# A change to a kernel

A Trainium2 kernel in Tile. Each change is traced through the code before it is run; then its result is given, and at the end why.

## The inputs

From the reference program:

~~~python
D_MODEL = 1024
BATCH = 1
SEQ = 512
DEPTH = 2
HEAD_DIM = 64
N_DIFF_HEADS = 6
DIFF_QK_DIM = HEAD_DIM // 2
N_GQA_HEADS = 6
N_GQA_KV_HEADS = 2
GQA_GROUP = N_GQA_HEADS // N_GQA_KV_HEADS
N_MEM_HEADS = 4
N_MEM = 256
GRID_W = 64
Q_BLOCK = 128
ROPE_THETA = 10000.0
NORM_EPS = 1e-6
DIFF_W = N_DIFF_HEADS * HEAD_DIM
GQA_W = N_GQA_HEADS * HEAD_DIM
GQA_KV_W = N_GQA_KV_HEADS * HEAD_DIM
MEM_W = N_MEM_HEADS * HEAD_DIM
D_MIX = DIFF_W + GQA_W + MEM_W
IN_SIZES = [DIFF_W, DIFF_W, DIFF_W, DIFF_W, GQA_W, GQA_KV_W, GQA_KV_W, GQA_W, MEM_W, MEM_W]
D_IN = sum(IN_SIZES)
IN_OFFSETS = [int(v) for v in np.cumsum(IN_SIZES)[:-1]]
N_MIXERS = 4
D_FF = 2816
EPS = 1e-6
S5_GROUP = 16
S5_GROUPS = D_MODEL // S5_GROUP
S5_STATE = 64
DT_MIN = 1e-3
DT_MAX = 1e-1
CONV_W = 31
GM_CHUNK = 128
GM_E = 2 * D_MODEL
GM_HEADS = 8
AT_HEADS = D_MODEL // HEAD_DIM
PATTERNS = ((128, 1), (512, 4), (2048, 16))
N_PATTERNS = len(PATTERNS)
BLOCK = 128
NUM_BUCKETS = 32
MAX_DISTANCE = 2048
def setup_inputs(seed=0):
    out = dict(first_inputs(seed))
    for name, value in second_inputs(seed + 1).items():
        if name != "x":
            out[name + "_2"] = value
    return out
def setup_inputs(seed=0):
    import zlib
    import numpy as np
    out = dict(_drawn_inputs(seed))
    spreads = {}
    factors = {'gqa_q_norm': 8.0,
     'gqa_k_norm': 8.0,
     'mem_norm': 8.0,
     's5_a_re_2': 200.0,
     's5_b_glu_2': 24.809,
     'cv_b_in_2': 8.0,
     'cv_dw_b_2': 6.848,
     'cv_ln_b_2': 8.0,
     'cv_b_out_2': 7.793,
     'diff_lambda': 4.411,
     'diff_subln': 8.0,
     's5_a_im_2': 38.928,
     's5_log_dt_2': 41.472,
     's5_b_re_2': 54.216,
     's5_b_im_2': 53.84,
     's5_c_re_2': 53.992,
     's5_c_im_2': 53.744}
    for name, (base, spread) in spreads.items():
        noise = np.random.default_rng([zlib.crc32(name.encode()), seed]).standard_normal(out[name].shape)
        drawn = base * np.exp(spread * noise) if base else spread * noise
        out[name] = __import__('jax').numpy.asarray(drawn.astype(out[name].dtype))
    for name, factor in factors.items():
        out[name] = (out[name] * factor).astype(out[name].dtype)
    return out
~~~

## The kernel

This version passes the check below. Parts that the changes do not touch are left out, as marked.

~~~python
import math
from contextlib import ExitStack
import concourse.bass as bass
import concourse.tile as tile
from concourse import mybir
from concourse.masks import make_identity
F32 = mybir.dt.float32
F32R = mybir.dt.float32r
I32 = mybir.dt.int32
AF = mybir.ActivationFunctionType
ALU = mybir.AluOpType
AX = mybir.AxisListType
P = 128
D = 1024
T = 4
# ... lines 16 to 54 left out
class Kern:
    def __init__(self, ctx, tc, aps):
        self.tc, self.nc, self.a = tc, tc.nc, aps
        nc = self.nc
        self.pool = ctx.enter_context(tc.tile_pool(name="sb", bufs=1))
        self.psp = ctx.enter_context(tc.tile_pool(name="ps", bufs=1, space=bass.MemoryType.PSUM))
        self.dram = ctx.enter_context(tc.tile_pool(name="dr", bufs=1, space=bass.MemoryType.DRAM))
        self.cnt = 0
        self.ident = self.sb([P, P], F32, "ident", 1)
# ... lines 64 to 74 left out
    def sb(self, shape, dt, tag, bufs):
        return self.pool.tile(shape, dt, tag=tag, bufs=bufs, name=self.name())
    def u4(self, shape, dt=F32):
        return self.sb(shape, dt, "u4", 10)
    def u8(self, shape, dt=F32):
        return self.sb(shape, dt, "u8", 6)
    def s2(self, shape, dt=F32):
        return self.sb(shape, dt, "s2", 5)
    def st(self, n):
        return self.sb([P, n], F32, "st", 24)
    def ps(self, tag, shape=None):
        bufs = {"big": 2, "pj": 1, "av": 1, "tp": 2}[tag]
        shape = shape or ([P, 2, 512] if tag == "big" else [P, 512])
        return self.psp.tile(shape, F32, tag=tag, bufs=bufs, name=self.name())
    def pjav(self):
        self.flip ^= 1
        return self.ps("pj" if self.flip else "av")
    def act(self, k):
        return (self.act0 if k < 4 else self.act1)[:, k % 4]
# ... lines 94 to 96 left out
        for k0, nk in _groups(kt, n):
            c = nk * n
            o = off + P * k0 * n
            raw = self.sb([P, 1024], F32, "raw", 2)
# ... lines 101 to 112 left out
    def splith(self, h, l, src):
        nc = self.nc
        nc.scalar.activation(h, src, AF.Copy)
        nc.vector.tensor_tensor(out=l, in0=src, in1=h.bitcast(F32), op=ALU.subtract)
# ... lines 117 to 133 left out
    def prenorm(self, xt, g, dest, t):
        nc = self.nc
        xn = self.u4([P, D])
        ss = self.st(1)
        nc.scalar.activation(xn, xt, AF.Square, accum_out=ss)
# ... lines 139 to 143 left out
    def to_parts(self, src, dst):
        nc = self.nc
        tp = self.ps("tp", [P, 4, P])
# ... lines 147 to 153 left out
    def chain(self, t, y0, ss0, ps1, gpost, mul, nxt, bias=None):
# ... lines 155 to 158 left out
        src = ps1
        if bias is not None:
            src = t1
            nc.vector.tensor_tensor(out=t1, in0=ps1, in1=bias[:, 512:1024], op=ALU.add)
        nc.scalar.activation(junk, src, AF.Square, accum_out=ss1)
# ... lines 164 to 172 left out
    def half0(self, ps, gpost, bias=None):
        nc = self.nc
        y0 = self.s2([P, 512])
        ss0 = self.st(1)
        src = ps
        if bias is not None:
            nc.vector.tensor_tensor(out=y0, in0=ps, in1=bias[:, 0:512], op=ALU.add)
            src = y0
        junk = y0 if bias is None else self.u4([P, 512])
        nc.scalar.activation(junk, src, AF.Square, accum_out=ss0)
        nc.vector.tensor_tensor(out=y0, in0=src, in1=gpost[:, 0:512], op=ALU.mult)
        return y0, ss0
    def gpost_tile(self, row):
        g = self.sb([P, D], F32, "gb", 1)
        self.nc.sync.dma_start(out=g, in_=self.a["gv"][row:row + 1, :].partition_broadcast(P))
        return g
    def out_proj(self, key0, key1, lhs, gpost, mul, nxt, bias=None):
        ws = list(self.load(key0))
        ys = []
        for t in range(T):
            ps = self.pjav()
            for k in range(8):
                self.mm3(ps, lhs(k, t), ws[k], k == 0, k == 7)
            ys.append(self.half0(ps, gpost, bias))
        ws = list(self.load(key1))
        for t in range(T):
            ps = self.pjav()
            for k in range(8):
                self.mm3(ps, lhs(k, t), ws[k], k == 0, k == 7)
            self.chain(t, *ys[t], ps, gpost, mul, nxt, bias)
    def ffn(self, i, s, nxt, hook=None):
        nc = self.nc
        gts = []
        pair = None
        def gate(f, ps):
            nonlocal pair
            if f < 10:
                gt = self.u4([P, 2, 512], F32R)
            else:
                if f % 2 == 0:
                    pair = self.u8([P, 2, 2, 512], F32R)
                gt = pair[:, f % 2]
            sg = self.s2([P, 512])
            gg = self.s2([P, 512])
            nc.scalar.activation(sg, ps[:, 0], AF.Silu)
            nc.vector.tensor_tensor(out=gg, in0=sg, in1=ps[:, 1], op=ALU.mult)
            self.splith(gt[:, 0], gt[:, 1], gg)
            gts.append(gt)
        for f0 in range(0, NF, 2):
            if f0 == 0:
                ws = [list(self.load(("U", i, s, f))) for f in (0, 1)]
                pss = [self.ps("big") for f in (0, 1)]
                for hf in range(2):
                    c = slice(hf * 256, hf * 256 + 256)
# ... lines 227 to 233 left out
                if hook:
                    hook(0)
            else:
                for f in (f0, f0 + 1):
                    ws = list(self.load(("U", i, s, f)))
                    ps = self.ps("big")
# ... lines 240 to 244 left out
                    if hook:
                        hook(f - 1)
# ... lines 247 to 249 left out
        bg = [self.ps("big"), self.ps("big")]
# ... lines 251 to 255 left out
        b2 = self.ps("big")
        acc = [self.ps("pj"), self.ps("av"), b2[:, 0], b2[:, 1]]
# ... lines 258 to 268 left out
    def attn(self, l, nxt):
# ... lines 270 to 272 left out
        par = self.sb([P, 792], F32, "par", 1)
# ... lines 274 to 279 left out
        S = {}
# ... lines 281 to 297 left out
        def turn(st, lo, n, dst, t):
            tp = self.ps("tp", [P, 4, P])
# ... lines 300 to 302 left out
        def half_split(h, lo, src):
            act.activation(h, src, AF.Copy, scale=0.5)
            v.scalar_tensor_tensor(out=lo, in0=src, scalar=0.5, in1=h.bitcast(F32), op0=ALU.mult, op1=ALU.subtract)
# ... lines 306 to 310 left out
        def chunk_d(ci):
            qT = self.u8([P, 4, 512], F32R)
            kT = self.u8([P, 4, 512], F32R)
            vS = self.u4([P, T, 2, P], F32R)
            S["D", ci] = qT, kT, vS
            ws = list(self.load(("D", l, ci)))
            late = None
            for t in range(T):
                ps = self.ps("pj")
                yield from proj(ps[:, 0:384], self.atok(t), ws)
                ab = self.s2([P, 2, 256])
                for cs in range(2):
                    for qk in range(2):
                        o = 32 * cs + 16 * qk
                        v.tensor_tensor(
                            out=ab[:, cs, qk * P:qk * P + P].rearrange("p (g f) -> p g f", f=16),
                            in0=ps[:, qk * P:qk * P + P].rearrange("p (g f) -> p g f", f=16),
                            in1=rt[:, t, o:o + 16].unsqueeze(1).to_broadcast([P, 8, 16]), op=ALU.mult)
                self.splith(vS[:, t, :, 0:64], vS[:, t, :, 64:128], ps[:, 256:384].rearrange("p (h e) -> p h e", h=2))
                rq = self.s2([P, 8, 32])
                roped(ab.rearrange("p c (g h f) -> p c g h f", h=2, f=16), rq.rearrange("p g (h f) -> p g h f", h=2))
                yield
                if late:
                    late()
                st = self.u4([P, 8, P], F32R)
                for qk in range(2):
# ... lines 337 to 343 left out
                    self.splith(h, lo, s.unsqueeze(2).to_broadcast([P, 4, 2, 32]))
                def late(st=st, t=t):
                    turn(st, 0, 4, qT, t)
                    turn(st, 4, 4, kT, t)
            yield
            late()
            yield
        def chunk_g(ci):
            qT = self.u8([P, 3, 512], F32R)
            kT = self.u4([P, 2, 512], F32R)
            vS = self.s2([P, T, P], F32R)
            S["G", ci] = qT, kT, vS
            gcs = S["gcs"]
            ws = list(self.load(("G", l, ci)))
            late = None
            for t in range(T):
                ps = self.ps("pj")
# ... lines 361 to 372 stand in the diff
                v.tensor_tensor(out=xn, in0=q4, in1=r.unsqueeze(2).to_broadcast([P, 4, 64]), op=ALU.mult)
                ab = self.s2([P, 2, 4, 64])
                for cs in range(2):
                    v.tensor_tensor(out=ab[:, cs, 0:3], in0=xn[:, 0:3], in1=gcs[:, t, cs, 0].unsqueeze(1).to_broadcast([P, 3, 64]), op=ALU.mult)
                    v.tensor_tensor(out=ab[:, cs, 3], in0=xn[:, 3], in1=gcs[:, t, cs, 1], op=ALU.mult)
                rq = sq
                roped(ab.rearrange("p c h (a x f) -> p c (h a) x f", a=2, x=2), rq.rearrange("p h (a x f) -> p (h a) x f", a=2, x=2))
                yield
                st = self.u4([P, 5, P], F32R)
                self.splith(st[:, 0:3, 0:64], st[:, 0:3, 64:128], rq[:, 0:3])
                self.splith(st[:, 3].rearrange("p (c e) -> p c e", c=2), st[:, 4].rearrange("p (c e) -> p c e", c=2),
                            rq[:, 3].unsqueeze(1).to_broadcast([P, 2, 64]))
                def late(st=st, t=t):
                    turn(st, 0, 3, qT, t)
                    turn(st, 3, 2, kT, t)
            yield
            late()
            yield
        def chunk_mem():
            memT = [self.u8([P, 4, 2, 256], F32R) for _ in range(2)]
            gn = self.gain(4 + l)
            for m in range(2):
                mt = self.u4([P, D])
                nc.sync.dma_start(out=mt, in_=self.a["mem"][:, m * D:(m + 1) * D])
                self.prenorm(mt, gn, lambda k0: memT[k0 // 4][:, :, :, m * P:(m + 1) * P], m)
                yield
            kT = self.u8([P, 4, 2, 256], F32R)
            vS = self.u4([P, 2, 4, P], F32R)
            ws = list(self.load(("MKV", l)))
            for m in range(2):
                ps = self.ps("pj")
                yield from proj(ps, [[memT[k // 4][:, k % 4, p, m * P:(m + 1) * P] for p in range(2)] for k in range(8)], ws)
                st = self.u4([P, 4, 2, P], F32R)
                kv = ps[:, 0:256].rearrange("p (h e) -> p h e", h=4).unsqueeze(2).to_broadcast([P, 4, 2, 64])
                self.splith(st[:, :, 0].rearrange("p h (c e) -> p h c e", c=2), st[:, :, 1].rearrange("p h (c e) -> p h c e", c=2), kv)
                half_split(vS[:, m, :, 0:64], vS[:, m, :, 64:128], ps[:, 256:512].rearrange("p (h e) -> p h e", h=4))
                yield
# ... lines 410 to 416 left out
            for t in range(T):
                ps = self.ps("pj")
                yield from proj(ps[:, 0:256], self.atok(t), ws)
                st = self.s2([P, 4, P], F32R)
                q4 = ps[:, 0:256].rearrange("p (h e) -> p h e", h=4)
# ... lines 422 to 428 left out
                ps = self.ps("pj")
# ... lines 430 to 448 left out
        def unit_scores(u):
            kind, ci, hd, t0 = u["id"]
            if kind == "D":
                qT, kT, _ = S["D", ci]
                sc = self.ps("big")
# ... lines 454 to 456 left out
            elif kind == "G":
                qT, kT, _ = S["G", ci]
                sc = self.ps("big")
# ... lines 460 to 466 left out
            else:
                qT, kT, _ = S["M"]
                sc = self.ps("big", [P, T, 256])
# ... lines 470 to 483 left out
        def unit_turn(u):
# ... lines 485 to 487 left out
            if kind == "M":
                for q in range(2):
                    tp = self.ps("tp", [P, 2, 2, P])
# ... lines 491 to 500 left out
            for i in range(1 if kind == "D" else 2):
                c = slice((t0 + i) * P, (t0 + i + 1) * P)
                tp = self.ps("tp", [P, T, P])
# ... lines 504 to 510 left out
        def unit_av(u):
# ... lines 512 to 514 left out
            vS = S["M"][2] if kind == "M" else S[kind, ci][2]
            head = kind, ci, hd
            if head not in S:
                S[head] = self.ps("av")
            acc = S[head]
            nk = 2 if kind == "M" else T
            for hf in ((0, 1) if kind == "M" else (t0 // 2,)):
                c = slice(hf * 256, hf * 256 + 256)
                for kt in range(nk):
                    vs = {"D": lambda: vS[:, kt, hd], "G": lambda: vS[:, kt], "M": lambda: vS[:, kt, hd]}[kind]()
                    kp = kt + 2 * (hd % 2) if kind == "M" else kt
# ... lines 526 to 528 left out
        def unit_out(u):
# ... lines 530 to 535 left out
            o = self.ps("tp", [P, T, 64])
# ... lines 537 to 548 left out
            act.activation(os[:, 0], o, AF.Copy)
# ... lines 550 to 557 left out
            g.tensor_tensor(out=mh, in0=os[:, 0], in1=q.unsqueeze(2).to_broadcast([P, T, 64]), op=ALU.mult)
            g.tensor_tensor(out=mh, in0=mh, in1=sub.unsqueeze(1).to_broadcast([P, T, 64]), op=ALU.mult)
        for _ in chunk_d(0):
            pass
        tables()
        S["mix"] = self.sb([P, T, D], F32, "x", 1)
        pth = self.u8([P, T, 512], F32R)
        ptl = self.u8([P, T, 512], F32R)
        units = [dict(id=("D", ci, hd, t)) for ci in range(3) for hd in range(2) for t in range(T)]
        units += [dict(id=("G", ci, hd, t)) for ci in range(2) for hd in range(3) for t in (0, 2)]
        units += [dict(id=("M", 0, hd, 0)) for hd in range(4)]
        n = len(units)
        fill = [(8, chunk_d(1)), (16, chunk_d(2)), (24, chunk_g(0)), (30, chunk_g(1)), (36, chunk_mem()), (n + 6, chunk_gate(0))]
        def step(i):
            nonlocal fill
            k = 2
            while fill and k > 0:
                try:
                    next(fill[0][1])
# ... lines 577 to 579 left out
        def need(i):
            while fill and i < n and fill[0][0] <= i:
                for _ in fill[0][1]:
                    pass
                fill.pop(0)
        unit_scores(units[0])
        unit_scores(units[1])
        exps(units[0])
# ... lines 588 to 593 stand in the diff
            if 0 <= i - 1 < n:
                unit_low(units[i - 1])
            first = i < n and units[i]["id"][0] == "M" and units[i]["id"][2] == 0
            if first:
                unit_av(units[i - 1])
# ... lines 599 to 606 left out
        for _, f in fill:
            for _ in f:
                pass
        for _ in chunk_gate(1):
            pass
        self.x = self.sb([P, T, D], F32, "x", 1)
# ... lines 613 to 615 left out
    def round_(self, out, x, mul):
        m = 12582912.0
        self.nc.vector.tensor_scalar(out=out, in0=x, scalar1=mul, scalar2=m, op0=ALU.mult, op1=ALU.add)
        self.nc.vector.tensor_scalar(out=out, in0=out, scalar1=m, scalar2=None, op0=ALU.subtract)
    def stt(self, out, a, s, b, op0, op1):
        self.nc.vector.scalar_tensor_tensor(out=out, in0=a, scalar=s, in1=b, op0=op0, op1=op1)
    def small(self, n):
        return self.sb([P, n], F32, f"sm{n}", 10)
    def exp_(self, out, x, n):
        nc = self.nc
        v = nc.vector
        y, k, p, a, b = (self.small(n) for _ in range(5))
# ... lines 628 to 631 left out
        cs = [1.0 / 5040, 1.0 / 720, 1.0 / 120, 1.0 / 24, 1.0 / 6, 0.5, 1.0]
# ... lines 633 to 639 left out
        for src, dst in ((a, i), (b, j)):
# ... lines 641 to 644 left out
    def sincos(self, cos, sin, y, n):
# ... lines 646 to 649 left out
        rest = math.pi / 2 - c1
# ... lines 651 to 654 left out
        src = y
        for cc in (c1, c2, c3, c4):
            self.stt(r, q, -cc, src, ALU.mult, ALU.add)
            src = r
        v.tensor_tensor(out=z, in0=r, in1=r, op=ALU.mult)
        v.tensor_scalar(out=s, in0=z, scalar1=-1.9515295891e-4, scalar2=None, op0=ALU.mult)
        for cc in (8.3321608736e-3, -1.6666654611e-1):
# ... lines 662 to 665 left out
        for cc in (-1.388731625493765e-3, 4.166664568298827e-2, -0.5):
            self.stt(c, c, cc, z, ALU.add, ALU.mult)
        v.tensor_scalar(out=c, in0=c, scalar1=1.0, scalar2=None, op0=ALU.add)
        m, mm, od, ev = (self.small(n) for _ in range(4))
# ... lines 670 to 682 left out
        v.tensor_tensor(out=cos, in0=cos, in1=z, op=ALU.subtract)
    def lambdas(self):
        nc = self.nc
        lp = self.s2([P, 2, 4, 32])
        nc.sync.dma_start(out=lp, in_=self.a["lamp"].partition_broadcast(P))
        pr = self.s2([P, 2, 2, 32])
        for j in range(2):
            nc.vector.tensor_tensor(out=pr[:, :, j], in0=lp[:, :, 2 * j], in1=lp[:, :, 2 * j + 1], op=ALU.mult)
        s = self.sb([P, 4], F32, "lam", 1)
        nc.vector.tensor_reduce(out=s, in_=pr.rearrange("p l j e -> p (l j) e"), axis=AX.X, op=ALU.add)
        self.exp_(s, s, 4)
        self.neglam = self.sb([P, 2], F32, "nlam", 1)
        for l in range(2):
            lam0 = 0.8 - 0.6 * math.exp(-0.3 * l)
            nc.vector.tensor_tensor(out=self.neglam[:, l:l + 1], in0=s[:, 2 * l + 1:2 * l + 2], in1=s[:, 2 * l:2 * l + 1], op=ALU.subtract)
            nc.vector.tensor_scalar(out=self.neglam[:, l:l + 1], in0=self.neglam[:, l:l + 1], scalar1=lam0, scalar2=None, op0=ALU.subtract)
    def cmul(self, cr, ci, ar, ai, br, bi, n):
# ... lines 700 to 703 left out
        z, w = self.small(n), self.small(n)
        v.tensor_tensor(out=z, in0=ar, in1=bi, op=ALU.mult)
        v.tensor_tensor(out=w, in0=ai, in1=br, op=ALU.mult)
        v.tensor_tensor(out=cr, in0=x, in1=y, op=ALU.subtract)
# ... lines 708 to 714 stand in the diff
        self.s5d = self.sb([P, 32], F32, "s5d", 1)
        nc.sync.dma_start(out=self.s5d[96:128], in_=self.a["s5d"])
        ar, ai, ld = pr[:, 0], pr[:, 1], pr[:, 2]
        dt, mag, t0 = self.small(32), self.small(32), self.small(32)
        self.exp_(dt, ld, 32)
        v.tensor_tensor(out=t0, in0=dt, in1=ar, op=ALU.mult)
        self.mag = prm[:, 992:1024]
        self.exp_(self.mag, t0, 32)
        uc = prm[:, 96:544].rearrange("p (m a j) -> p m a j", m=7, a=2)
        ang = self.small(32)
        v.tensor_tensor(out=ang, in0=dt, in1=ai, op=ALU.mult)
        u = prm[:, 544:672].rearrange("p (m a j) -> p m a j", m=2, a=2)
        self.sincos(u[:, 0, 0], u[:, 0, 1], ang, 32)
        self.pw = prm[:, 672:928].rearrange("p (m a j) -> p m a j", m=4, a=2)
        pw = self.pw
        for j in range(2):
            v.tensor_tensor(out=pw[:, 0, j], in0=self.mag, in1=u[:, 0, j], op=ALU.mult)
        den, nr, fr, fi, x = (self.small(32) for _ in range(5))
        f = prm[:, 928:992].rearrange("p (a j) -> p a j", a=2)
        v.tensor_tensor(out=den, in0=ar, in1=ar, op=ALU.mult)
        v.tensor_tensor(out=x, in0=ai, in1=ai, op=ALU.mult)
        v.tensor_tensor(out=den, in0=den, in1=x, op=ALU.add)
        v.reciprocal(out=den, in_=den)
        v.tensor_scalar(out=nr, in0=pw[:, 0, 0], scalar1=1.0, scalar2=None, op0=ALU.subtract)
        v.tensor_tensor(out=fr, in0=nr, in1=ar, op=ALU.mult)
        v.tensor_tensor(out=x, in0=pw[:, 0, 1], in1=ai, op=ALU.mult)
        v.tensor_tensor(out=fr, in0=fr, in1=x, op=ALU.add)
        v.tensor_tensor(out=f[:, 0], in0=fr, in1=den, op=ALU.mult)
        v.tensor_tensor(out=fi, in0=pw[:, 0, 1], in1=ar, op=ALU.mult)
        v.tensor_tensor(out=x, in0=nr, in1=ai, op=ALU.mult)
        v.tensor_tensor(out=fi, in0=fi, in1=x, op=ALU.subtract)
        v.tensor_tensor(out=f[:, 1], in0=fi, in1=den, op=ALU.mult)
        for a, b, c in ((0, 0, 1), (1, 0, 2), (1, 1, 3)):
            self.cmul(pw[:, c, 0], pw[:, c, 1], pw[:, a, 0], pw[:, a, 1], pw[:, b, 0], pw[:, b, 1], 32)
        v.tensor_tensor(out=self.mag, in0=self.mag, in1=self.mag, op=ALU.mult)
        v.tensor_tensor(out=self.mag, in0=self.mag, in1=self.mag, op=ALU.mult)
        self.cmul(u[:, 1, 0], u[:, 1, 1], u[:, 0, 0], u[:, 0, 1], u[:, 0, 0], u[:, 0, 1], 32)
        src = u[:, 1]
        for m in range(7):
            self.cmul(uc[:, m, 0], uc[:, m, 1], src[:, 0], src[:, 1], src[:, 0], src[:, 1], 32)
            src = uc[:, m]
        self.uc = uc
        bb = self.u8([P, 2, 32, 32])
        nc.sync.dma_start(out=bb, in_=self.a["s5b"])
        cc = self.u8([P, 2, 32, 32])
        nc.sync.dma_start(out=cc, in_=self.a["s5c"])
        for hf in range(2):
            js = slice(16 * hf, 16 * hf + 16)
            mt = self.u8([P, 2, 2, 16, 32])
            for m in range(2):
                for ri in range(2):
                    v.tensor_tensor(out=mt[:, m, ri], in0=bb[:, ri, js], in1=f[:, m, js].unsqueeze(2).to_broadcast([P, 16, 32]), op=ALU.mult)
            v.tensor_tensor(out=bb[:, 0, js], in0=mt[:, 0, 0], in1=mt[:, 1, 1], op=ALU.subtract)
            v.tensor_tensor(out=bb[:, 1, js], in0=mt[:, 0, 1], in1=mt[:, 1, 0], op=ALU.add)
        nci = self.u4([P, 32, 32])
        nc.gpsimd.tensor_scalar(out=nci, in0=cc[:, 1], scalar1=-1.0, scalar2=None, op0=ALU.mult)
# ... lines 771 to 783 stand in the diff
                    v.tensor_tensor(out=mt[:, m, ri], in0=bb[:, ri, js], in1=pws(2 - t, m), op=ALU.mult)
            v.tensor_tensor(out=wt[:, 0, :, t], in0=mt[:, 0, 0], in1=mt[:, 1, 1], op=ALU.subtract)
# ... lines 786 to 910 stand in the diff
            z2 = self.u8([P, 2, 2, 512], F32R)
            for ff in range(2):
                f = 2 * f2 + ff
                ps = self.pjav()
# ... lines 915 to 917 left out
                sg, gf = self.s2([P, 512]), self.s2([P, 512])
                nc.scalar.activation(sg, ps, AF.Sigmoid, bias=bgl[:, f:f + 1])
                af = self.act(f)
                g.tensor_tensor(out=gf, in0=af[:, 0].bitcast(F32), in1=af[:, 1].bitcast(F32), op=ALU.add)
                v.tensor_tensor(out=gf, in0=gf, in1=sg, op=ALU.mult)
                self.splith(z2[:, ff, 0], z2[:, ff, 1], gf)
            zt.append(z2)
# ... lines 925 to 927 left out
    def conv(self, nxt):
        nc, v, g = self.nc, self.nc.vector, self.nc.gpsimd
        par = self.sb([P, 792], F32, "par", 1)
        cp = par[:, 0:288].rearrange("p (f e) -> p f e", f=8)
        nc.sync.dma_start(out=cp, in_=self.a["cvp"])
        wh = self.sb([P, 8, 31], F32R, "cvh", 1)
        wl = par[:, 288:536].rearrange("p (f e) -> p f e", f=8)
        v.tensor_copy(wh, cp[:, :, 5:36])
        v.tensor_tensor(out=wl, in0=cp[:, :, 5:36], in1=wh.bitcast(F32), op=ALU.subtract)
        ones = self.sb([P, P], F32, "ones", 1)
# ... lines 938 to 940 left out
        cs = []
        for f in range(8):
            ws = list(self.load(("CI", f)))
            ps = self.ps("big")
            halves = [slice(0, 256), slice(256, 512)] if f == 0 else [slice(0, 512)]
# ... lines 946 to 963 left out
            pc = self.ps("pj")
# ... lines 965 to 975 left out
            if mean is None:
                mean = self.ps("av")
            nc.tensor.matmul(mean, ones, a, start=(f == 0), stop=(f == 7))
        var = self.ps("pj")
        for f in range(8):
            v.scalar_tensor_tensor(out=cs[f], in0=mean, scalar=-1.0 / D, in1=cs[f], op0=ALU.mult, op1=ALU.add)
            sq = self.s2([P, 512])
            nc.scalar.activation(sq, cs[f], AF.Square)
            nc.tensor.matmul(var, ones, sq, start=(f == 0), stop=(f == 7))
        vd = self.s2([P, T, P])
        v.tensor_tensor(out=vd, in0=var.rearrange("p (t c) -> p t c", t=T), in1=self.ident.unsqueeze(1).to_broadcast([P, T, P]), op=ALU.mult)
# ... lines 987 to 990 left out
        v.tensor_tensor(out=vd, in0=self.ident.unsqueeze(1).to_broadcast([P, T, P]), in1=vc.unsqueeze(2).to_broadcast([P, T, P]), op=ALU.mult)
        rs = self.ps("pj")
        nc.tensor.matmul(rs, ones, vd.rearrange("p t c -> p (t c)"), start=True, stop=True)
        for f in range(8):
            v.tensor_tensor(out=cs[f], in0=cs[f], in1=rs, op=ALU.mult)
            s = self.s2([P, 512])
            nc.scalar.activation(s, cs[f], AF.Silu, scale=cp[:, f, 3:4], bias=cp[:, f, 4:5])
            af = self.act(f).rearrange("p r (t c) -> p r t c", t=T)
            self.splith(af[:, 0], af[:, 1], s.rearrange("p (c t) -> p t c", t=T))
# ... lines 1000 to 1002 left out
    def run(self, out, phases):
        nc = self.nc
        rows = {"a0": 0, "a1": 1, "f00": 6, "s5": 7, "f01": 8, "f10": 9, "cv": 10, "f11": 11}
        self.xsave = self.dram.tile([P, T, D], F32, name="xsave")
        xin = self.a["x"].rearrange("p (t d) -> p t d", t=T)
        self.x = self.sb([P, T, D], F32, "x", 1)
# ... lines 1009 to 1011 left out
        for t in range(T):
            self.prenorm(self.x[:, t], g, self.act_dest(t), t)
        self.xsrc = xin
        if "a0" in phases or "a1" in phases:
# ... lines 1016 to 1024 stand in the diff
            state = {}
            def nxt(t, last=last, following=following, state=state):
                if last:
                    nc.sync.dma_start(out=out[:, t * D:(t + 1) * D], in_=self.x[:, t])
# ... lines 1029 to 1032 left out
                    nc.sync.dma_start(out=self.xsave[:, t], in_=self.x[:, t])
                self.prenorm(self.x[:, t], state["g"], self.act_dest(t), t)
            if ph[0] == "a":
                self.attn(int(ph[1]), nxt)
                self.xsrc = self.xsave
# ... lines 1038 to 1049 stand in the diff
            else:
                self.conv(nxt)
def block_kernel(tc, W, x, mem, gv, hg, lamp, rope, s5p, s5d, s5b, s5c, s5g, cvp, out, phases=ALL):
    aps = dict(W=W, x=x, mem=mem, gv=gv, hg=hg, lamp=lamp, rope=rope, s5p=s5p, s5d=s5d, s5b=s5b, s5c=s5c, s5g=s5g, cvp=cvp)
    with ExitStack() as ctx:
        Kern(ctx, tc, aps).run(out, phases)
def _layout(np, a):
    from numpy import ascontiguousarray as cont
    W = np.empty(WSIZE, np.float32)
    def put(key, w):
        kt, n, off = PLAN[key]
        v = w.reshape(kt, P, n).transpose(1, 0, 2)
        for k0, nk in _groups(kt, n):
            o = off + P * k0 * n
            W[o:o + P * nk * n] = v[:, k0:k0 + nk].reshape(-1)
    for l in range(2):
        w = a["w_in"][l]
        dq, dk, dv, dg, gq, gk, gvv, gg, mq, mg = np.split(w, np.cumsum([384, 384, 384, 384, 384, 128, 128, 384, 256])[:9], axis=1)
        for i in range(3):
            c = slice(128 * i, 128 * i + 128)
# ... lines 1070 to 1079 left out
    for i in range(2):
        for s in range(2):
            w1, w3, w2 = a["ffn_w1_2"][i, s], a["ffn_w3_2"][i, s], a["ffn_w2_2"][i, s]
            for f in range(NF):
                c = slice(P * f, P * f + P)
# ... lines 1085 to 1112 left out
    cc, cs = tables(pos % 64, 32)
    q = 32.0 ** -0.5
    rope = np.concatenate([lc * q, lc, ls * q, ls, rc, cc, rs, cs], 1).astype(np.float32)
# ... lines 1116 to 1120 left out
    r["s5d"] = cont(a["s5_d_2"][0].reshape(2, 32, 16).transpose(0, 2, 1).reshape(32, 32))
# ... lines 1122 to 1136 left out
_ORDER = ["W", "x", "mem", "gv", "hg", "lamp", "rope", "s5p", "s5d", "s5b", "s5c", "s5g", "cvp"]
def kernel(**inputs):
# ... lines 1139 to 1141 left out
    arrays = _layout(_np, {k: _np.asarray(v) for k, v in inputs.items()})
    nc = _bacc.Bacc("TRN2", target_bir_lowering=False, num_devices=1)
    args, given = [], {}
    for name in _ORDER:
        v = arrays[name]
# ... lines 1147 to 1153 stand in the diff
~~~

## The check

Each version is built for the chip and then run in the instruction-level simulator with its race detector on. The run must end, and the outputs must be finite and agree with the reference within bounds. A version can fail by a data race, a semaphore race, a deadlock, NaN or inf, wrong values, a read of memory that it has not written, or a refusal by the build. The simulator fills memory that was never written with NaN and refuses most reads of bytes that still belong to an earlier tile. Tile gives a tile its slot at its first write; tiles of one tag take their slots in the order in which the code first writes them, while other ready work may be reordered; a deadlock over slots is found when the kernel is built.

## Change 1, to the kernel above

~~~diff
--- before.py
+++ after.py
@@ -361,12 +361,13 @@
                 yield from proj(ps[:, 0:320], self.atok(t), ws)
                 sq = self.s2([P, 4, 64])
                 xn = self.s2([P, 4, 64])
-                q4 = ps[:, 0:256].rearrange("p (h e) -> p h e", h=4)
-                act.activation(sq, q4, AF.Square)
+                q4 = xn
+                act.activation(xn, ps[:, 0:256].rearrange("p (h e) -> p h e", h=4), AF.Copy)
+                half_split(vS[:, t, 0:64], vS[:, t, 64:128], ps[:, 256:320])
+                g.tensor_tensor(out=sq, in0=xn, in1=xn, op=ALU.mult)
                 ss = self.st(4)
                 v.tensor_reduce(out=ss, in_=sq, axis=AX.X, op=ALU.add)
                 r = self.rsq(ss, 4, 64 * EPS, 8.0)
-                half_split(vS[:, t, 0:64], vS[:, t, 64:128], ps[:, 256:320])
                 yield
                 if late:
                     late()
@@ -588,6 +589,7 @@
         for i in range(n + 2):
             if i + 2 < n:
                 need(i + 2)
+            if i + 2 < n:
                 unit_scores(units[i + 2])
             if i + 1 < n:
                 exps(units[i + 1])
@@ -708,7 +710,7 @@
         v.tensor_tensor(out=ci, in0=z, in1=w, op=ALU.add)
     def s5_params(self):
         nc, v = self.nc, self.nc.vector
-        self.mats = self.dram.tile([4, P, 8, 1024], F32, name="mats")
+        self.mats = self.dram.tile([8, P, 2, 4, 512], F32, name="mats")
         prm = self.u4([P, 1024])
         pr = prm[:, 0:96].rearrange("p (a j) -> p a j", a=3)
         nc.sync.dma_start(out=pr, in_=self.a["s5p"])
@@ -771,13 +773,13 @@
         self.bb, self.cc, self.nci = bb, cc, nci
     def s5_batch(self, b):
         nc, v, g = self.nc, self.nc.vector, self.nc.gpsimd
-        js = slice(8 * b, 8 * b + 8)
+        js = slice(4 * b, 4 * b + 4)
         bb, cc, nci, pw = self.bb, self.cc, self.nci, self.pw
         def pws(k, m):
-            return pw[:, k, m, js].unsqueeze(2).to_broadcast([P, 8, 32])
-        wt = self.u8([P, 2, 8, T, 32])
-        wo = self.u8([P, 2, 8, T, 32])
-        mt = self.u8([P, 2, 2, 8, 32])
+            return pw[:, k, m, js].unsqueeze(2).to_broadcast([P, 4, 32])
+        wt = self.u4([P, 2, 4, T, 32])
+        td = self.u8([P, 4, 512])
+        mt = self.s2([P, 2, 2, 4, 32])
         for t in range(3):
             for m in range(2):
                 for ri in range(2):
@@ -786,125 +788,154 @@
             v.tensor_tensor(out=wt[:, 1, :, t], in0=mt[:, 0, 1], in1=mt[:, 1, 0], op=ALU.add)
         for ri in range(2):
             v.tensor_copy(wt[:, ri, :, 3], bb[:, ri, js])
-        kp = self.ps("av", [P, 8, 32])
-        for j in range(8):
-            nc.tensor.matmul(kp[:, j], wt[:, 0, j].rearrange("p t h -> p (t h)"), cc[:, 0, 8 * b + j], start=True, stop=False)
-            nc.tensor.matmul(kp[:, j], wt[:, 1, j].rearrange("p t h -> p (t h)"), nci[:, 8 * b + j], start=False, stop=True)
-        td = self.u8([P, 2, 1024])
-        tt = td[:, 0].rearrange("p (j t h) -> p j t h", j=8, t=T)
-        k0 = self.s2([P, 8, 32])
-        g.tensor_tensor(out=k0[96:128], in0=self.ident[96:128, 96:128].unsqueeze(1).to_broadcast([32, 8, 32]),
-                        in1=self.s5d[96:128, js].unsqueeze(2).to_broadcast([32, 8, 32]), op=ALU.mult)
-        v.tensor_tensor(out=k0[96:128], in0=k0[96:128], in1=kp[96:128], op=ALU.add)
+        k0 = self.s2([P, 4, 32])
+        g.tensor_tensor(out=k0[96:128], in0=self.ident[96:128, 96:128].unsqueeze(1).to_broadcast([32, 4, 32]),
+                        in1=self.s5d[96:128, js].unsqueeze(2).to_broadcast([32, 4, 32]), op=ALU.mult)
         g.memset(td[:, 0], 0.0)
-        for t2 in range(T):
-            for t in range(t2 + 1):
-                s = t + 3 - t2
-                src = k0[96:128] if s == 3 else kp[32 * s:32 * s + 32]
-                nc.scalar.activation(tt[32 * t:32 * t + 32, :, t2], src, AF.Copy)
-        d0 = td[:, 1].rearrange("p (j c) -> p j c", j=8)
-        g.tensor_copy(d0, self.mag[:, js].unsqueeze(2).to_broadcast([P, 8, P]))
+        d0 = td[:, 1].rearrange("p (j c) -> p j c", j=4)
+        g.tensor_copy(d0, self.mag[:, js].unsqueeze(2).to_broadcast([P, 4, P]))
         g.memset(d0[:, :, 0], 0.0)
-        nc.sync.dma_start(out=self.mats[b, :, 6:8], in_=td)
+        wo = td[:, 2:4].rearrange("p r (j t h) -> p r j t h", j=4, t=T)
         for t in range(T):
             for m in range(2):
                 for ri in range(2):
                     v.tensor_tensor(out=mt[:, m, ri], in0=cc[:, ri, js], in1=pws(t, m), op=ALU.mult)
             v.tensor_tensor(out=wo[:, 0, :, t], in0=mt[:, 0, 0], in1=mt[:, 1, 1], op=ALU.subtract)
             self.stt(wo[:, 1, :, t], mt[:, 0, 1], -1.0, mt[:, 1, 0], ALU.mult, ALU.subtract)
-        nc.sync.dma_start(out=self.mats[b, :, 2:4], in_=wo.rearrange("p r j t h -> p r (j t h)"))
-        wv = self.u8([P, 2, 8, P])
+        yield
+        kp = self.ps("av", [P, 4, 32])
+        for j in range(4):
+            nc.tensor.matmul(kp[:, j], wt[:, 0, j].rearrange("p t h -> p (t h)"), cc[:, 0, 4 * b + j], start=True, stop=False)
+            nc.tensor.matmul(kp[:, j], wt[:, 1, j].rearrange("p t h -> p (t h)"), nci[:, 4 * b + j], start=False, stop=True)
+        wv = self.u8([P, 4, 512])
         for ri in range(2):
-            for q in range(2):
-                tp = self.ps("tp", [P, 4, P])
-                for j in range(4):
-                    nc.tensor.transpose(tp[:, j], wt[:, ri, 4 * q + j].rearrange("p t h -> p (t h)"), self.ident)
-                nc.scalar.activation(wv[:, ri, 4 * q:4 * q + 4], tp, AF.Copy)
-        nc.sync.dma_start(out=self.mats[b, :, 0:2], in_=wv.rearrange("p r j c -> p r (j c)"))
-    def s5_phase(self, b):
-        nc, g = self.nc, self.nc.gpsimd
-        js = slice(8 * b, 8 * b + 8)
-        e = self.u8([P, 2, 8, P])
-        mt = self.u8([P, 2, 2, 8, 64])
+            tp = self.ps("tp", [P, 4, P])
+            for j in range(4):
+                nc.tensor.transpose(tp[:, j], wt[:, ri, j].rearrange("p t h -> p (t h)"), self.ident)
+            nc.scalar.activation(wv[:, ri], tp.rearrange("p j c -> p (j c)"), AF.Copy)
+        e = wv[:, 2:4].rearrange("p r (j c) -> p r j c", j=4)
         g.memset(e[:, 0, :, 0], 1.0)
         g.memset(e[:, 1, :, 0], 0.0)
+        m2 = self.u4([P, 2, 2, 4, 64])
         m = 1
         for s in range(7):
             for q in range(2):
-                pb = self.uc[:, s, q, js].unsqueeze(2).to_broadcast([P, 8, m])
+                pb = self.uc[:, s, q, js].unsqueeze(2).to_broadcast([P, 4, m])
                 for ri in range(2):
-                    g.tensor_tensor(out=mt[:, q, ri, :, 0:m], in0=e[:, ri, :, 0:m], in1=pb, op=ALU.mult)
-            g.tensor_tensor(out=e[:, 0, :, m:2 * m], in0=mt[:, 0, 0, :, 0:m], in1=mt[:, 1, 1, :, 0:m], op=ALU.subtract)
-            g.tensor_tensor(out=e[:, 1, :, m:2 * m], in0=mt[:, 0, 1, :, 0:m], in1=mt[:, 1, 0, :, 0:m], op=ALU.add)
+                    g.tensor_tensor(out=m2[:, q, ri, :, 0:m], in0=e[:, ri, :, 0:m], in1=pb, op=ALU.mult)
+            g.tensor_tensor(out=e[:, 0, :, m:2 * m], in0=m2[:, 0, 0, :, 0:m], in1=m2[:, 1, 1, :, 0:m], op=ALU.subtract)
+            g.tensor_tensor(out=e[:, 1, :, m:2 * m], in0=m2[:, 0, 1, :, 0:m], in1=m2[:, 1, 0, :, 0:m], op=ALU.add)
             m *= 2
-        nc.sync.dma_start(out=self.mats[b, :, 4:6], in_=e.rearrange("p r j c -> p r (j c)"))
+        nc.sync.dma_start(out=self.mats[b, :, 0], in_=wv)
+        tt = td[:, 0].rearrange("p (j t h) -> p j t h", j=4, t=T)
+        v.tensor_tensor(out=k0[96:128], in0=k0[96:128], in1=kp[96:128], op=ALU.add)
+        for t2 in range(T):
+            for t in range(t2 + 1):
+                s = t + 3 - t2
+                src = k0[96:128] if s == 3 else kp[32 * s:32 * s + 32]
+                nc.scalar.activation(tt[32 * t:32 * t + 32, :, t2], src, AF.Copy)
+        nc.sync.dma_start(out=self.mats[b, :, 1], in_=td)
+        yield
     def s5(self, nxt):
         nc, v, g = self.nc, self.nc.vector, self.nc.gpsimd
         xs = [self.u4([P, 8, T, 32]) for _ in range(4)]
         bgl = self.sb([P, 8], F32, "bgl", 1)
         nc.sync.dma_start(out=bgl, in_=self.a["s5g"])
-        for ch in range(2):
+        def w_in(ch):
             ws = list(self.load(("SI", ch)))
             for t in range(T):
-                ps = self.pjav()
+                ps = self.ps("pj")
                 for k, a in enumerate(self.atok(t)):
                     self.mm3(ps, a, ws[k], k == 0, k == 7)
                 for hf in range(2):
                     nc.scalar.activation(xs[2 * ch + hf][:, :, t], ps[:, hf * 256:hf * 256 + 256].rearrange("p (j h) -> p j h", h=32), AF.Copy)
-        for b in range(4):
-            x = xs[b]
-            wv = self.u8([P, 2, 8, P])
-            nc.sync.dma_start(out=wv, in_=self.mats[b, :, 0:2].rearrange("p r (j c) -> p r j c", j=8))
-            cs = self.u8([P, 2, 1024])
-            nc.sync.dma_start(out=cs, in_=self.mats[b, :, 4:6])
-            td = self.u8([P, 2, 1024])
-            nc.sync.dma_start(out=td, in_=self.mats[b, :, 6:8])
-            wo = self.u8([P, 2, 8, P])
-            nc.sync.dma_start(out=wo, in_=self.mats[b, :, 2:4].rearrange("p r (j c) -> p r j c", j=8))
-            for q in range(2):
-                c = slice(512 * q, 512 * q + 512)
-                tp = self.ps("tp", [P, 4, P])
+                yield
+        N = [dict() for _ in range(8)]
+        def block(n):
+            return xs[n // 2][:, 4 * (n % 2):4 * (n % 2) + 4]
+        def enter(n):
+            s = N[n]
+            s["wv"] = wv = self.u8([P, 4, 512])
+            nc.sync.dma_start(out=wv, in_=self.mats[n, :, 0])
+            s["td"] = td = self.u8([P, 4, 512])
+            nc.sync.dma_start(out=td, in_=self.mats[n, :, 1])
+            x = block(n)
+            tp = self.ps("tp", [P, 4, P])
+            for j in range(4):
+                nc.tensor.transpose(tp[:, j], x[:, j].rearrange("p t h -> p (t h)"), self.ident)
+            s["u"] = u = self.s2([P, 4, P])
+            nc.scalar.activation(u, tp, AF.Copy)
+            s["vv"] = vv = self.ps("big")
+            for ri in range(2):
                 for j in range(4):
-                    nc.tensor.transpose(tp[:, j], x[:, 4 * q + j].rearrange("p t h -> p (t h)"), self.ident)
-                u = self.s2([P, 4, P])
-                nc.scalar.activation(u, tp, AF.Copy)
-                vv = self.ps("big")
-                for ri in range(2):
-                    for j in range(4):
-                        nc.tensor.matmul(vv[:, ri, j * P:j * P + P], wv[:, ri, 4 * q + j], u[:, j], start=True, stop=True)
-                m1, m2, r = self.u4([P, 2, 512]), self.u4([P, 2, 512]), self.u4([P, 2, 512])
-                cb = cs[:, 0, c].unsqueeze(1).to_broadcast([P, 2, 512])
-                sb = cs[:, 1, c].unsqueeze(1).to_broadcast([P, 2, 512])
-                v.tensor_tensor(out=m1, in0=vv, in1=cb, op=ALU.mult)
-                v.tensor_tensor(out=m2, in0=vv, in1=sb, op=ALU.mult)
-                g.tensor_tensor(out=m1[:, 0], in0=m1[:, 0], in1=m2[:, 1], op=ALU.add)
-                g.tensor_tensor(out=m1[:, 1], in0=m1[:, 1], in1=m2[:, 0], op=ALU.subtract)
-                for ri in range(2):
-                    v.tensor_tensor_scan(out=r[:, ri], data0=td[:, 1, c], data1=m1[:, ri], initial=0.0, op0=ALU.mult, op1=ALU.add)
-                v.tensor_tensor(out=m1, in0=r, in1=cb, op=ALU.mult)
-                v.tensor_tensor(out=m2, in0=r, in1=sb, op=ALU.mult)
-                s4 = r.rearrange("p r (j c) -> p r j c", j=4)
-                a4 = m1.rearrange("p r (j c) -> p r j c", j=4)
-                b4 = m2.rearrange("p r (j c) -> p r j c", j=4)
-                g.tensor_tensor(out=s4[:, 0, :, 1:P], in0=a4[:, 0, :, 0:P - 1], in1=b4[:, 1, :, 0:P - 1], op=ALU.subtract)
-                g.tensor_tensor(out=s4[:, 1, :, 1:P], in0=a4[:, 1, :, 0:P - 1], in1=b4[:, 0, :, 0:P - 1], op=ALU.add)
-                g.memset(s4[:, :, :, 0], 0.0)
-                yp = self.pjav()
-                for j in range(4):
-                    o = yp[:, j * P:j * P + P]
-                    jj = 4 * q + j
-                    nc.tensor.matmul(o, u[:, j], td[:, 0, jj * P:jj * P + P], start=True, stop=False)
-                    nc.tensor.matmul(o, s4[:, 0, j], wo[:, 0, jj], start=False, stop=False)
-                    nc.tensor.matmul(o, s4[:, 1, j], wo[:, 1, jj], start=False, stop=True)
-                gb = x[:, 4 * q:4 * q + 4].rearrange("p j t h -> p (j t h)")
-                for j in range(4):
-                    nc.scalar.activation(gb.rearrange("p (t j h) -> p j t h", t=T, j=4)[:, j], yp[:, j * P:j * P + P].rearrange("p (t h) -> p t h", t=T), AF.Gelu_apprx_tanh)
-                f = 2 * b + q
-                tp = self.ps("tp", [P, 4, P])
-                for t in range(T):
-                    nc.tensor.transpose(tp[:, t], gb[:, t * P:t * P + P], self.ident)
-                af = self.act(f)
-                self.splith(af[:, 0], af[:, 1], tp.rearrange("p t c -> p (t c)"))
+                    nc.tensor.matmul(vv[:, ri, j * P:j * P + P], wv[:, ri, j * P:j * P + P], u[:, j], start=True, stop=True)
+        def rotate(n):
+            s = N[n]
+            wv, td, vv = s["wv"], s["td"], s["vv"]
+            m1, m2, r = self.u4([P, 2, 512]), self.u4([P, 2, 512]), self.u4([P, 2, 512])
+            cb = wv[:, 2].unsqueeze(1).to_broadcast([P, 2, 512])
+            sb = wv[:, 3].unsqueeze(1).to_broadcast([P, 2, 512])
+            v.tensor_tensor(out=m1, in0=vv, in1=cb, op=ALU.mult)
+            v.tensor_tensor(out=m2, in0=vv, in1=sb, op=ALU.mult)
+            g.tensor_tensor(out=m1[:, 0], in0=m1[:, 0], in1=m2[:, 1], op=ALU.add)
+            v.tensor_tensor(out=m1[:, 1], in0=m1[:, 1], in1=m2[:, 0], op=ALU.subtract)
+            for ri in (1, 0):
+                v.tensor_tensor_scan(out=r[:, ri], data0=td[:, 1], data1=m1[:, ri], initial=0.0, op0=ALU.mult, op1=ALU.add)
+            s["r"], s["m1"], s["m2"] = r, m1, m2
+        def rotate_back(n):
+            s = N[n]
+            r, m1, m2, wv = s["r"], s["m1"], s["m2"], s["wv"]
+            cb = wv[:, 2].unsqueeze(1).to_broadcast([P, 2, 512])
+            sb = wv[:, 3].unsqueeze(1).to_broadcast([P, 2, 512])
+            v.tensor_tensor(out=m1, in0=r, in1=cb, op=ALU.mult)
+            v.tensor_tensor(out=m2, in0=r, in1=sb, op=ALU.mult)
+            s4 = r.rearrange("p r (j c) -> p r j c", j=4)
+            a4 = m1.rearrange("p r (j c) -> p r j c", j=4)
+            b4 = m2.rearrange("p r (j c) -> p r j c", j=4)
+            g.memset(s4[:, :, :, 0], 0.0)
+            g.tensor_tensor(out=s4[:, 0, :, 1:P], in0=a4[:, 0, :, 0:P - 1], in1=b4[:, 1, :, 0:P - 1], op=ALU.subtract)
+            v.tensor_tensor(out=s4[:, 1, :, 1:P], in0=a4[:, 1, :, 0:P - 1], in1=b4[:, 0, :, 0:P - 1], op=ALU.add)
+            s["s4"] = s4
+        def leave(n):
+            s = N[n]
+            u, td, s4 = s["u"], s["td"], s["s4"]
+            yp = self.ps("av")
+            for j in range(4):
+                o = yp[:, j * P:j * P + P]
+                c = slice(j * P, j * P + P)
+                nc.tensor.matmul(o, u[:, j], td[:, 0, c], start=True, stop=False)
+                nc.tensor.matmul(o, s4[:, 0, j], td[:, 2, c], start=False, stop=False)
+                nc.tensor.matmul(o, s4[:, 1, j], td[:, 3, c], start=False, stop=True)
+            s["gb"] = gb = block(n).rearrange("p j t h -> p (j t h)")
+            for j in range(4):
+                nc.scalar.activation(gb.rearrange("p (t j h) -> p j t h", t=T, j=4)[:, j], yp[:, j * P:j * P + P].rearrange("p (t h) -> p t h", t=T), AF.Gelu_apprx_tanh)
+        def turned(n):
+            gb = N[n]["gb"]
+            tp = self.ps("tp", [P, 4, P])
+            for t in range(T):
+                nc.tensor.transpose(tp[:, t], gb[:, t * P:t * P + P], self.ident)
+            af = self.act(n)
+            self.splith(af[:, 0], af[:, 1], tp.rearrange("p t c -> p (t c)"))
+        for _ in w_in(0):
+            pass
+        rest = w_in(1)
+        stages = (enter, rotate, rotate_back, leave, turned)
+        late = []
+        for i in range(8 + len(stages) - 1):
+            for k in reversed(range(len(stages))):
+                if 0 <= i - k < 8:
+                    if k == 4 and i - k < 4 and rest is not None:
+                        late.append(i - k)
+                        continue
+                    stages[k](i - k)
+            if i < 4:
+                next(rest)
+            if i == 3:
+                rest = None
+            if rest is None:
+                for n in late:
+                    turned(n)
+                late = []
         zt = []
         for f2 in range(4):
             ws = list(self.load(("SG", f2)))
@@ -1016,9 +1047,9 @@
             self.lambdas()
         if "s5" in phases and "f00" not in phases:
             self.s5_params()
-            for b in range(4):
-                self.s5_batch(b)
-                self.s5_phase(b)
+            for b in range(8):
+                for _ in self.s5_batch(b):
+                    pass
         for i, ph in enumerate(phases):
             last = i == len(phases) - 1
             following = None if last else phases[i + 1]
@@ -1038,12 +1069,15 @@
             elif ph[0] == "f":
                 hook = None
                 if ph == "f00" and "s5" in phases:
-                    def hook(f):
+                    def hook(f, gens=[]):
                         if f == 0:
                             self.s5_params()
-                        elif f <= 4:
-                            self.s5_batch(f - 1)
-                            self.s5_phase(f - 1)
+                        elif f <= 9:
+                            if f <= 8:
+                                gens.append(self.s5_batch(f - 1))
+                                next(gens[-1])
+                            if f > 1:
+                                next(gens[f - 2])
                 self.ffn(int(ph[1]), int(ph[2]), nxt, hook)
             elif ph == "s5":
                 self.s5(nxt)
@@ -1147,7 +1181,7 @@
         given[f"in_{name}"] = v
         args.append(nc.dram_tensor(f"in_{name}", v.shape, mybir.dt.from_np(v.dtype), kind="ExternalInput").ap())
     args.append(nc.dram_tensor("out_0", (P, T * D), F32, kind="ExternalOutput").ap())
-    with tile.TileContext(nc) as tc:
+    with tile.TileContext(nc, schedule_with_timeline_sim=True) as tc:
         block_kernel(tc, *args)
     r = _run(nc, [given], core_ids=[0])
     return r.results[0]["out_0"].reshape(1, 512, D)
~~~

### Trace

**Step 1. The diff, in order.**
- `chunk_g`: `q4` becomes `xn` (tag s2), copied from PSUM by ScalarE. The square moves to GpSimd and `half_split` moves earlier.
- Unit loop: `if i + 2 < n` is repeated around `unit_scores`.
- `s5_params`: `mats` becomes `[8, P, 2, 4, 512]` in DRAM.
- `s5_batch`: 8 batches of 4 columns, written as a generator with two halves. `wt` moves from u8 to u4, `mt` from u8 to s2; `td` and `wv` are u8; a new `m2` is u4; `kp` is in "av", the transposes in "tp". `s5_phase` is folded in.
- `s5`: a five-stage pipeline over 8 blocks, using u8, s2, u4, "big", "av", "tp" and "pj".
- `run`: a loop over 8 generators. The hook now works at f = 0 to 9 instead of 0 to 4.
- `TileContext(nc, schedule_with_timeline_sim=True)`.

**Step 2. `chunk_g`.** Does `xn` get overwritten before the square reads it? ScalarE writes `xn`, GpSimd reads it into `sq`, and VectorE later runs `out=xn, in0=q4` with the same access pattern on both sides, element for element. Tile orders these accesses. GpSimd sees only SBUF operands (`sq`, `xn`), which the Trainium skill's PSUM page demands, since that engine has no PSUM access. `half_split` reads `ps[:, 256:320]`, inside the 320 columns projected. Closed.

**Step 3. The repeated `if`.** Both conditions are equal and `need` does not change `i` or `n`. Nothing differs.

**Step 4. Shapes in `s5_batch`.**
- `wt` `[2,4,4,32]` is 1024 floats: 4 KiB, a u4.
- `td` and `wv` are 2048 floats, u8.
- `mt` `[2,2,4,32]` is 512 floats, s2.
- `m2` `[2,2,4,64]` is 1024 floats, u4.

`js` for b = 7 is 28 to 31 of 32. `mats[b, :, 0]` is `[P,4,512]`, matching `wv`: slots 0 and 1 hold the transposes, 2 and 3 hold `e`. `td` holds Toeplitz, decay and the two `wo` planes. All four planes of both tiles are written before their DMA: `td[:, 0]` by memset and the copies, `e` by the doubling to 128 columns (m = 1, 2, ..., 64). Shapes agree.

**Step 5. When does the hook run inside the FFN?** `hook(0)` runs after f = 0, 1. For f ≥ 2 the call is `hook(f - 1)`. Batch k starts at `hook(k+1)`, in iteration f = k + 2, and its second half runs at `hook(k+2)`, iteration f = k + 3. Batch 7 therefore starts in iteration 9 and ends in iteration 10. The old version ended at `hook(4)`, iteration 5.

**Step 6. Question: does u4, with 10 slots, still suffice?** Long holders:
- `gate` has `if f < 10: gt = self.u4([P, 2, 512], F32R)`, and `gts.append(gt)`. These tiles are the down projection's left operands. That projection's accumulators are `bg`, `b2` and `acc`, taken after the f loop: 8 banks together, while the loop itself still needs "big". So each gate keeps its slot beyond the loop.
- `prm = self.u4([P, 1024])` holds `pw`, `self.mag` and `uc` as slices. The second half of every batch reads `self.uc[:, s, q, js]`, so `prm` lives to batch 7's second half.
- `nci = self.u4([P, 32, 32])` is read by the `kp` matmuls in the second half, so it also lives to batch 7.

Ten gates and two parameter tiles are 12 long holders, before `wt` and `m2` are counted.

**Step 7. The old count.** After iteration 5 the gates are 0 to 5 (6 slots), plus `prm` and `nci`: 8. Of the SBUF tags, batches 0 to 3 used only u8 and s2 there. Once `hook(4)` finished, `prm` and `nci` were free and gates 6 to 9 brought the count to 10. The old constants fit exactly.

**Step 8. The new count by hand.** The place of `gate(f)` relative to the hook lies in left-out lines; take gate first. The u4 order is gate 0, gate 1, prm, nci, gate 2, wt0, gate 3, wt1, m2_0, gate 4, wt2, m2_1, gate 5, wt3, m2_2, gate 6, wt4, m2_3, gate 7, wt5, m2_4, and so on.
- After gate 2 and wt0: 3 + 2 + 1 = 6 slots.
- After gate 6 with wt4: 7 + 2 + 1 = 10, and m2_3 needs another until wt3 or wt4 frees one.
- Gate 7, at best: gates 0 to 7 are 8, plus `prm` and `nci`: all 10.
- wt5 then has no slot.

Could reordering rescue it? The only holders are gates, freed after the loop, and `prm` and `nci`, freed after batch 7. Batch 7 needs wt7 and m2_7, which come after wt5 in the tag's order. The down projection needs gates 8 and 9, also after wt5. No holder can leave.

**Step 9. Does the left-out placement matter?** If the hook comes before `gate(f)`, at `hook(9)` in iteration 10 gates 0 to 9 already precede m2_7: 12 with `prm` and `nci`. If gates lagged by one iteration more, gates 0 to 8 are 9, plus 2, still 11. Every order exceeds 10 while batch 7's reads are pending. The cycle is closed in each case.

**Step 10. The other tags in the hook.** u8: `bb`, `cc`, two `td` in flight, one `wv` make 5 of 6; the first `pair` of the FFN arrives at f = 10. This is not the stopping place.

**Step 11. The new `s5`.** u4: four `xs` leave six; at `rotate(n)` the live ones are `r` of n-1 plus three new ones, 4. u8: at `enter(n)` two older `td`, one older `wv` and two new make 5 of 6. s2: `u` lives from `enter` to `leave`, 3 at a time at most. `turned` for blocks 0 to 3 writes `self.act(n)`, which `w_in(1)` reads; `w_in(1)` is drained at i = 3, and the first `turned` is at i = 4. That part holds.

**Step 12. Weighing.** The phase list itself is left out, but `rows` names both f00 and s5, and the hook was built for that pair. The u4 exhaustion does not depend on timing. The forecast is a slot deadlock, found at build: wt or a gate waits for a slot that only `prm`, `nci` or the gates could give up, and these wait for tiles behind it.

Verdict before the run: it deadlocks (chance of passing: 4 in 100).

### Result

The version deadlocked.

~~~text
DeadlockException: Deadlock detected!
Tile t2104_12321 (needed by I-12322, InstDMACopy from kernel.py::187) is waiting for a slot of tag 'gb' of pool 'sb' (bufs=1); all of that tag's slots are held by t1822_10462.
Tile t1656_9040 (needed by I-9047, InstTensorTensor from kernel.py::787) is waiting for a slot of tag 'u4' of pool 'sb' (bufs=10); all of that tag's slots are held by t1467_7778, t1470_7785, t1473_7793, t1555_8050, t1563_8113, t1577_8233, t1596_8433, t1615_8633, t1634_8833, t1653_9033.
Tile t1692_9434 (needed by I-9436, InstActivation from kernel.py::217) is waiting for a slot of tag 's2' of pool 'sb' (bufs=5); all of that tag's slots are held by t1658_9042, t1659_9063, t1674_9235, t1677_9242, t1678_9263.
Tile t1724_9732 (needed by I-9733, InstMatmult from kernel.py::110) is waiting for a slot of tag 'big' of pool 'ps' (bufs=2); all of that tag's slots are held by t1690_9384, t1709_9584.
Tile t1749_9928 (needed by I-9929, InstDMACopy from kernel.py::101) is waiting for a slot of tag 'raw' of pool 'sb' (bufs=2); all of that tag's slots are held by t1740_9861, t1746_9922.
Tile t1741_9863 (needed by I-9865, InstActivation from kernel.py::104) is waiting for a slot of tag 'w' of pool 'sb' (bufs=10); all of that tag's slots are held by t1719_9722, t1720_9723, t1722_9728, t1723_9729, t1728_9789, t1729_9790, t1731_9795, t1732_9796, t1738_9857, t1739_9858.
If the tiles on a line above must be live at the same time, raise bufs= for their tag or give some of them another tag.
  line 1184, in kernel: with tile.TileContext(nc, schedule_with_timeline_sim=True) as tc:
~~~

## Trying a fix

Step 8 found it: in the 'u4' line, t1656_9040 is wt5, written at 787, and the ten holders are gates 0 to 7, `prm` and `nci`. The hook's `f <= 9` spread set it off. Batch 7 must finish while only gates 0 to 5 hold slots.

~~~diff
--- before.py
+++ after.py
@@ -1073,10 +1073,11 @@
                         if f == 0:
                             self.s5_params()
-                        elif f <= 9:
-                            if f <= 8:
-                                gens.append(self.s5_batch(f - 1))
-                                next(gens[-1])
-                            if f > 1:
-                                next(gens[f - 2])
+                        elif f <= 4:
+                            for k in range(2 * f - 1, 2 * f + 1 + f // 4):
+                                if k <= 8:
+                                    gens.append(self.s5_batch(k - 1))
+                                    next(gens[-1])
+                                if k > 1:
+                                    next(gens[k - 2])
                 self.ffn(int(ph[1]), int(ph[2]), nxt, hook)
             elif ph == "s5":
~~~

Two batches enter at each of hooks 1 to 4, and hook 4 also finishes batch 7. There, gates 0 to 5, `prm` and `nci` leave two u4 slots; each `wt` is released by matmuls and transposes that need no u4, so `m2` can follow. Then ten gates fit. The margin is zero, u8 peaks near six, and the new `s5` pipeline has not yet run, but its counts fit. Chance of passing: 80 in 100.

The patched version passed the check.

The run confirms that the build now places every tile and that the outputs agree; the patched version was not run on a chip. The patch cures the fault and gives up the spread of the batches to iteration 10: all eight end by `hook(4)`. "Batch 7 must finish while only gates 0 to 5 hold slots" is too strict: by the same count, at `hook(5)` gates 0 to 6, `prm`, `nci` and wt7 fill exactly ten; that ending was not run.

## Why change 1 failed

The rule comes from the message and the code: a tile can wait only for a slot whose holder can finish without the tiles queued behind it. Here none of the ten holders could: the gates last through the whole loop, and the parameter tiles are read until the last batch.

The older kernel was protected because `hook(4)` ended its batches, which used no u4, before gate 6.

On a chip. The build stops while the instructions are being ordered, so no program exists and nothing reaches a chip.

The trace in hindsight. Steps 6 to 8 decided it: the end of step 8, at gate 7 and wt5, stands.

Step 6 has one false phrase, "8 banks together": `b2` is a third "big" tile and that tag has two slots, so it must reuse a slot of `bg`. At most two big tiles (4 banks) with "pj" and "av" make 6 at once. This did not affect the u4 count. Step 8's "7 + 2 + 1 = 10" after gate 6 leaves out wt3, which in code order is still to be read when wt4 is written; with both the count is 11, so wt4 must already wait for batch 3's matmuls and transposes, which can run first.

Step 9 left the order of `gate(f)` and hook open because those lines are not printed; the ids 9033 before 9040 fit gate first. The patch's count rests on that order, and on reads of the gates that are also left out; the ten holders in the message agree with both. Step 11's forecast for `s5` is supported by the patched version, which leaves that code unchanged.

To carry over. When a change stretches interleaved work over more iterations of a loop that accumulates tiles, recount at each trip every long-lived tile of each shared tag, including parameter tiles that the stretched work still reads, and add the new temporaries.
